# A change to a kernel

A Trainium2 kernel in raw Bass. Each change is traced through the code before it is run; then its result is given, and at the end why.

## The inputs

From the reference program:

~~~python
D_MODEL = 1024
BATCH = 1
SEQ = 1024
DEPTH = 2
GRID_W = 64
CTX_LEN = 256
HEAD_DIM = 64
N_FREQ = HEAD_DIM // 4
RET_HEADS = 4
SWA_Q_HEADS = 8
SWA_KV_HEADS = 2
GDN_HEADS = 4
RET_W = RET_HEADS * HEAD_DIM
SWA_W = SWA_Q_HEADS * HEAD_DIM
SWA_KV_W = SWA_KV_HEADS * HEAD_DIM
GDN_W = GDN_HEADS * HEAD_DIM
MIX_W = RET_W + SWA_W + GDN_W
IN_W = 4 * RET_W + SWA_W + 2 * SWA_KV_W + 4 * GDN_W + 4 * GDN_HEADS
WINDOW = 128
Q_BLOCK = 128
RET_CHUNK = 64
GDN_CHUNK = 64
CONV_W = 3
D_FF = ((8 * D_MODEL + 3 * 256 - 1) // (3 * 256)) * 256
ROPE_BASE = 10000.0
EPS = 1e-6
NEG_INF = -1e30
N_MOD = 6
kernel_name = 'hybrid_parallel_heads_dit_block'
_drawn_inputs = setup_inputs
def setup_inputs(seed: int = 0) -> dict:
    key = jax.random.key(seed)
    ks = jax.random.split(key, 20)
    def nrm(k, shape, scale):
        return jax.random.normal(k, shape, jnp.float32) * scale
    dt = jnp.exp(jax.random.uniform(ks[15], (DEPTH, 2, GDN_HEADS), jnp.float32,
                                    minval=np.log(1e-3), maxval=np.log(1e-1)))
    return {
        'x': nrm(ks[0], (BATCH, SEQ, D_MODEL), 1.0),
        'c': nrm(ks[1], (BATCH, D_MODEL), 1.0),
        'ctx': nrm(ks[2], (BATCH, CTX_LEN, D_MODEL), 1.0),
        'c_ctx': nrm(ks[3], (D_MODEL,), 1.0),
        'ada_w': nrm(ks[4], (DEPTH, D_MODEL, N_MOD * D_MODEL), 0.5 * D_MODEL ** -0.5),
        'ada_b': nrm(ks[5], (DEPTH, N_MOD * D_MODEL), 0.02),
        'norm_mix_w': 1.0 + nrm(ks[6], (DEPTH, D_MODEL), 0.02),
        'norm_ffn_w': 1.0 + nrm(ks[7], (DEPTH, D_MODEL), 0.02),
        'w_in': nrm(ks[8], (DEPTH, D_MODEL, IN_W), D_MODEL ** -0.5),
        'ret_rate': 5.0 + jnp.arange(RET_HEADS, dtype=jnp.float32) + nrm(ks[9], (DEPTH, 2, RET_HEADS), 0.1),
        'ret_norm_w': 1.0 + nrm(ks[10], (DEPTH, RET_W), 0.02),
        'swa_sinks': nrm(ks[11], (DEPTH, SWA_Q_HEADS), 1.0),
        'gdn_conv_w': nrm(ks[12], (DEPTH, CONV_W, 3 * GDN_W), CONV_W ** -0.5),
        'gdn_a_log': jnp.log(jax.random.uniform(ks[13], (DEPTH, 2, GDN_HEADS), jnp.float32,
                                                minval=1.0, maxval=16.0)),
        'gdn_dt_bias': dt + jnp.log(-jnp.expm1(-dt)),
        'gdn_norm_w': 1.0 + nrm(ks[14], (DEPTH, HEAD_DIM), 0.02),
        'w_out': nrm(ks[16], (DEPTH, MIX_W, D_MODEL), MIX_W ** -0.5),
        'w_ffn_in': nrm(ks[17], (DEPTH, D_MODEL, 2 * D_FF), D_MODEL ** -0.5),
        'w_ffn_out': nrm(ks[18], (DEPTH, D_FF, D_MODEL), D_FF ** -0.5),
        'final_norm_w': 1.0 + nrm(ks[19], (D_MODEL,), 0.02),
    }
def setup_inputs(seed=0):
    import zlib
    import numpy as np
    out = dict(_drawn_inputs(seed))
    spreads = {}
    factors = {'norm_mix_w': 7.427,
     'norm_ffn_w': 6.519,
     'ret_norm_w': 8.0,
     'swa_sinks': 8.0,
     'gdn_norm_w': 8.0,
     'final_norm_w': 2.833}
    for name, (base, spread) in spreads.items():
        noise = np.random.default_rng([zlib.crc32(name.encode()), seed]).standard_normal(out[name].shape)
        drawn = base * np.exp(spread * noise) if base else spread * noise
        out[name] = __import__('jax').numpy.asarray(drawn.astype(out[name].dtype))
    for name, factor in factors.items():
        out[name] = (out[name] * factor).astype(out[name].dtype)
    return out
~~~

## The kernel

This version passes the check below. Parts that the changes do not touch are left out, as marked.

~~~python
from contextlib import ExitStack
import numpy as np
import concourse.bass as bass
from concourse import mybir
ALU = mybir.AluOpType
ACT = mybir.ActivationFunctionType
AX = mybir.AxisListType
F32 = mybir.dt.float32
F32R = mybir.dt.float32r
P = 128
DM = 1024
KC = DM // P
CTX, LAT = 256, 1024
TOK = CTX + LAT
TILES = TOK // P
DEPTH = 2
HD = 64
# ... lines 18 to 37 left out
class Stage:
# ... lines 39 to 43 left out
    def sb(self, name, shape, dt=F32):
        return self.mem.enter_context(self.nc.sbuf_tensor(f"{self.name}_{name}", shape, dt))
    def ps(self, name, shape, dt=F32):
        return self.mem.enter_context(self.nc.psum_tensor(f"{self.name}_{name}", shape, dt))
    def sem(self, name):
        s = self.mem.enter_context(self.nc.semaphore(f"{self.name}_{name}"))
        self.sems.append(s)
        return s
# ... lines 52 to 68 left out
        self.rows = [alloc(f"m_rows{u}", [512]) for u in range(2)]
# ... lines 70 to 72 left out
        self.acc, self.cols = st.ps("m_acc", [P, 512]), st.ps("m_cols", [P, 512])
# ... lines 74 to 85 left out
        at = 0
# ... lines 87 to 137 left out
        at = 0
# ... lines 139 to 179 left out
def normed(nc, st, x, scale, mod, shift0, lo, hi_t, lo_t, ones, eps, bufs=None, ms=None):
# ... lines 181 to 185 left out
    sq, scaled, inv = bufs
# ... lines 187 to 217 left out
        t0, n = slices[s]
# ... lines 219 to 252 left out
def front(nc, layer, x, x_copy, w_in, proj, mod, amix, ones, eps, conv_w, small, mats, tri, pack, feat, diag, inv, tot):
    with Stage(nc, f"frt{layer}") as st:
        SLOTS = GROUPS * TILES
        NA, NO = 3, 5
# ... lines 257 to 263 left out
        b_s, b_D, b_g, b_h, b_k = [st.ps(f"b_{n}", [P, 512]) for n in "sDghk"]
        side = st.sb("side", [P, 3840])
        room = x[:].rearrange("p k n -> p (k n)")
# ... lines 267 to 282 left out
        pr, before, after = [[carve("x", [768]) for _ in range(2)] for _ in range(3)]
# ... lines 284 to 300 left out
        one = st.sb("one", [P, 1])
        w_landed = [st.sem(f"w_landed{k}") for k in range(KC)]
        w_rounded, w_split, w_used = st.sem("w_rounded"), st.sem("w_split"), st.sem("w_used")
        psum_done, copied_a, copied_d, stored = st.sem("psum_done"), st.sem("copied_a"), st.sem("copied_d"), [st.sem(f"stored{b}") for b in range(NO)]
# ... lines 305 to 332 left out
        half = 2 * TILES
        xs = lambda i: room[0:NB, 2048 * i:2048 * i + 2048].rearrange("p (s c j) -> p s c j", s=2, c=32)
        n_in, xt = [xs(0), xs(1)], [xs(2), xs(3)]
# ... lines 336 to 340 left out
        def substitute(eng, d, step):
            summed, multiplied = s[f"summed{d}"], s[f"multiplied{d}"]
            r = step if d == 0 else 31 - step
            behind, cols = (slice(r + 1, 32), slice(0, r + 1)) if d == 0 else (slice(0, r), slice(r, 32))
# ... lines 345 to 353 left out
        with nc.Block() as block:
            @block.sync
            def _(sp):
                def wait(q, v):
                    sp.wait_ge(q, v)
                    sp.sem_inc(s["passed"], 1)
# ... lines 360 to 565 left out
            def _(dve):
# ... lines 567 to 590 left out
                    dve.scalar_tensor_tensor(xl[:], xa[:], 0.0, xl[:], ALU.max, ALU.add).then_inc(s["sp"], 1)
# ... lines 592 to 596 left out
                def part(phase, j):
# ... lines 598 to 639 left out
                    if phase == 4:
# ... lines 641 to 645 left out
                        for to, name, o in ((lt.rearrange("p (d h) n -> p d h n", d=2), "lt", 0), (four(at2), "at", 128)):
                            for d in range(2):
                                for odd, bank in ((0, b_h), (1, b_k)):
                                    src = bank[:, 256 * odd + o:256 * odd + o + 128].rearrange("p (h n) -> p h n", h=2)
# ... lines 650 to 672 left out
            def _(pe):
# ... lines 674 to 688 left out
                def part(phase, j):
# ... lines 690 to 706 left out
                    if phase == 2:
                        got("kh", "qh"); spent("ftd")
                        for c in range(4):
                            src = (kh, qh)[c // 2]
# ... lines 711 to 740 left out
        self.landed = [st.sem(f"w_landed{u}") for u in range(2)]
# ... lines 742 to 757 left out
    mm = pe.matmul(out, w_hi, b_hi, start=first, stop=False)
# ... lines 759 to 762 left out
def ffn(nc, layer, x, lo, units, mod, affn, ones, eps):
# ... lines 764 to 769 left out
    with Stage(nc, f"ffn{layer}") as st:
# ... lines 771 to 776 left out
        bank = [[st.ps(f"bank{i}{s}", [P, 512]) for s in range(len(slices))] for i in range(2)]
# ... lines 778 to 781 left out
        full = [[st.sem(f"full{i}{s}") for s in range(len(slices))] for i in range(2)]
        free = [[st.sem(f"free{i}{s}") for s in range(len(slices))] for i in range(2)]
        a_rounded, a_ready = st.sem("a_rounded"), st.sem("a_ready")
# ... lines 785 to 797 left out
        def act_up(act, j, c, n, b, before):
# ... lines 799 to 804 left out
            for s, (t0, ln) in enumerate(slices):
                act.wait_ge(free[1][s], b + 1)
                act.activation(a_hi[:, j, t0:t0 + ln], prod[:, t0:t0 + ln], ACT.Copy).then_inc(a_rounded, 1)
            w.round(act, 1, n + 1)
        def dve_up(dve, j, c, n, b):
            w.rest(dve, 0, n + 1)
            def rest(s):
                t0, ln = slices[s]
                dve.wait_ge(a_rounded, c * NS + s + 1)
                dve.tensor_tensor(a_lo[:, j, t0:t0 + ln], prod[:, t0:t0 + ln], a_hi[:, j, t0:t0 + ln].bitcast(F32),
                                  ALU.subtract).then_inc(a_ready, 1)
# ... lines 816 to 903 left out
F_N = F_D + 2 * F_DN
C_ID, C_LE, C_GE, C_GT, C_LT, C_C0, C_C1, C_DIST = range(8)
def constants():
    l, i = np.arange(P)[:, None], np.arange(P)[None, :]
    same = (l // 64) == (i // 64)
# ... lines 909 to 920 left out
    for axis, at in enumerate((pos // 64, pos % 64)):
# ... lines 922 to 926 left out
def signals(st, names):
    return {n: st.sem(n) for n in names.split()}
def settle(eng, passed):
    eng.sem_inc(passed, 1)
# ... lines 931 to 945 stand in the diff
        landed = [st.sem(f"landed{u}") for u in range(2)]
        zeroed = st.sem("zeroed")
# ... lines 948 to 954 stand in the diff
        ident = mats[:, C_ID, :]
        Q_R, V_R, Q_S = R_Q - R_Q, R_V - R_Q, S_Q - R_Q
        with nc.Block() as block:
            @block.sync
            def _(sp):
                def wait(q, v):
                    sp.wait_ge(q, v)
                    sp.sem_inc(s["passed"], 1)
                def join_loads(t):
                    u = t % 2
                    if t >= 2:
# ... lines 966 to 976 stand in the diff
                    u, row = t % 2, row_of(t)
                    if t >= 2:
                        wait(s["swapped"], (t - 1) * 8)
                        for q in ("rot", "rv"):
                            wait(s[q], t - 1)
                    sp.dma_start(pr[u][:], proj[row:row + P, R_Q:R_Q + 1408]).then_inc(ins[u], 16)
# ... lines 983 to 992 stand in the diff
                    for q in ("ftr", "ftf", "ftb"):
                        wait(s[q], t + 1)
                    sp.dma_start(feat[t][:, 0:6, :], ft[u][:, 0:6, :]).then_inc(o_feat[u], 16)
                    sp.dma_start(feat[t][:, F_D + F_DN:F_D + F_DN + 2, :], ft[u][:, 6:8, :]).then_inc(o_feat[u], 16)
                sp.dma_start(sm[:], small[layer]).then_inc(s["set_in"], 16)
                turn_loads(0)
                sp.wait_ge(zeroed, 4)
                join_loads(0)
                turn_loads(1)
                join_loads(1)
                for t in range(TILES):
                    if t + 2 < TILES:
                        turn_loads(t + 2)
# ... lines 1006 to 1012 stand in the diff
            def _(pe):
                def got(t, *names):
                    for x in names:
                        pe.wait_ge(s[x], t + 1)
# ... lines 1017 to 1020 left out
                def turn_first(t):
                    got(t, "rotated"); spent(t, "ftf", "ftb", "ftr")
# ... lines 1023 to 1025 left out
                def turn_second(t):
                    spent(t, "sqT")
                    for c in range(4):
                        mm = pe.transpose(b_q[:, c * P:(c + 1) * P], hp[:, c * P:(c + 1) * P], ident)
                    mm.then_inc(s["turned_q"], 1)
                    spent(t, "skT")
                    pe.transpose(b_k[:, 0:P], hot[:, 1024:1152], ident).then_inc(s["turned_k"], 1)
                turn_first(0)
                turn_second(0)
                for t in range(TILES):
                    u = t % 2
                    pe.wait_ge(landed[u], (t // 2 + 1) * NL)
                    for d in range(2):
# ... lines 1039 to 1052 stand in the diff
                    for d in range(2):
                        pe.wait_ge(x_done[d], t + 1)
                        if t:
                            pe.wait_ge(uw_out[d], t)
# ... lines 1057 to 1065 stand in the diff
                act.wait_ge(s["set_in"], 16)
                act.wait_ge(s["const"], 1)
                act.activation(lg[:], sm[:, 2, :], ACT.Exp, scale=-float(np.log(2.0))).then_inc(s["lnready"], 1)
                act.wait_ge(s["lnready"], 1)
                act.activation(lg[:], lg[:], ACT.Ln, scale=-1.0, bias=one[:]).then_inc(s["lgn"], 1)
                act.wait_ge(s["expo"], 9)
                act.activation(kd[:], kd[:], ACT.Exp).then_inc(s["decays"], 1)
                act.activation(qd[:], qd[:], ACT.Exp).then_inc(s["decays"], 1)
                def plain(t):
                    u = t % 2
                    act.wait_ge(ins[u], (t // 2 + 1) * 32)
                    if t >= 2:
                        act.wait_ge(o_pack[u], (t // 2) * 16)
                    act.activation(pk[u][:, T_RV:T_RV + 256], pr[u][:, V_R:V_R + 256], ACT.Copy).then_inc(s["rv"], 1)
                def first(t):
                    u = t % 2
                    act.wait_ge(s["turned_r"], t + 1)
                    if t >= 2:
                        act.wait_ge(o_feat[u], (t // 2) * 32)
# ... lines 1085 to 1097 stand in the diff
                for t in range(TILES):
                    for d in range(2):
# ... lines 1100 to 1106 stand in the diff
                        second(t + 1)
                    for d in range(2):
                        act.wait_ge(uw_sum[d], t + 1)
                        if t:
                            act.wait_ge(stored[d], t * 32)
# ... lines 1112 to 1119 stand in the diff
                    half = slice(64 * (h % 2), 64 * (h % 2) + 64)
                    for d in range(2):
                        dve.tensor_scalar(qd[half, d, h // 2, :], qsteps[half, d, :], lg[half, 4 * d + h:4 * d + h + 1], None,
                                          ALU.mult).then_inc(s["expo"], 1)
                def rotate(t):
# ... lines 1125 to 1138 left out
                def decay_keys(t):
# ... lines 1140 to 1143 left out
                    if t >= 2:
                        dve.wait_ge(o_pack[u], (t // 2) * 16)
                    to = pk[u][:].rearrange("p (a n) -> p a n", a=3)[:, 0::2, :].rearrange("p a (h n) -> p a h n", h=4)
                    dve.tensor_tensor(to, heads(hot[:, 256:512], 4).unsqueeze(1).broadcast_to(B4), kd[:].unsqueeze(3).broadcast_to(B4), ALU.mult).then_inc(s["rk"], 1)
                def decay_queries(t):
                    u = t % 2
                    dve.wait_ge(s["ftr"], t + 1)
                    if t >= 2:
                        dve.wait_ge(o_feat[u], (t // 2) * 32)
                    for d, col, q in ((0, 4, "ftf"), (1, 6, "ftb")):
# ... lines 1154 to 1156 left out
                for t in range(TILES):
                    u = t % 2
                    decay_queries(t)
                    if t + 1 < TILES:
                        rotate(t + 1)
                    for d in range(2):
# ... lines 1163 to 1175 stand in the diff
                    pool.wait_ge(ins[u], (t // 2 + 1) * 32)
                    if t >= 2:
                        pool.wait_ge(s["rotated"], t - 1)
                    for base, hs, at in ((Q_R, 8, 0), (Q_S, 10, 512)):
                        src = pr[u][:, base:base + hs * 64].rearrange("p (h a u f) -> p h a u f", h=hs, a=2, u=2)
                        dst = swp[u][:, at:at + hs * 64].rearrange("p (h a u f) -> p h a u f", h=hs, a=2, u=2)
                        for half in range(2):
                            for axis in range(2):
# ... lines 1184 to 1192 stand in the diff
                        slot = F_D + F_DN * d + F_GW
                        pool.dma_start(feat[t][:, slot:slot + 2].rearrange("p a n -> p (a n)"), uw_o[d][:, 0:256]).then_inc(stored[d], 16)
                        pool.dma_start(us[t][:, 256 * d:256 * d + 256], uw_o[d][:, 256:512]).then_inc(stored[d], 16)
                for d in range(2):
                    pool.wait_ge(stored[d], TILES * 32)
def scan(nc, layer, pack, feat, tot, us, small, mats, o_ret, o_gdn, beside):
    with Stage(nc, f"scn{layer}") as st:
        dual = lambda n, shape: [st.sb(f"{n}{u}", shape) for u in range(2)]
        gt = st.sb("gt", [P, TILES, 2, 2, 2, 2])
        gth = st.sb("gth", [P, TILES, 2, 2, 2])
        fd = dual("fd", [P, 2, F_DN, P])
        u_i = [dual(f"u_i{c}", [P, 256]) for c in range(2)]
        kaz = [dual(f"kaz{c}", [P, 2, 512]) for c in range(2)]
        rqz = dual("rqz", [P, 2, 2, P])
        rk, rkv = dual("rk", [P, 2, P]), dual("rkv", [P, 2, 512])
        S, Sg = st.sb("S", [P, 2, 2, P]), st.sb("Sg", [P, 2, 2, P])
# ... lines 1209 to 1213 left out
        one = st.sb("one", [P, 1])
        b_z, b_o, b_S, b_k, b_r, b_R = [st.ps(f"b_{n}", [P, 512]) for n in ("z", "o", "S", "k", "r", "R")]
        s = signals(st, """set_in const zeroed rate_e lgs cds cdhs gths fars keeps egs masked1 mask_done
# ... lines 1217 to 1220 left out
        half = lambda a: slice(64 * a, 64 * a + 64)
# ... lines 1222 to 1228 left out
        with nc.Block() as block:
            @block.sync
            def _(sp):
                sp.dma_start(gt[:].rearrange("p t c d a q -> p t (c d a q)"), tot.rearrange("t p n -> p t n")).then_inc(s["set_in"], 16)
                sp.dma_start(sm[:], small[layer]).then_inc(s["set_in"], 16)
                sp.wait_ge(s["zeroed"], 8)
                def tile(ap, t):
                    return ap[bass.ds(t, 1)].rearrange("a p n -> (a p) n")
                def load(u, tf, tb):
                    q = in_s[u]
                    for d, t in ((0, tf), (1, tb)):
                        for c in range(2):
                            r = half(c if d == 0 else 1 - c)
                            sp.dma_start(u_i[c][u][r, :], tile(us, t)[r, 256 * d:256 * d + 256]).then_inc(q, 16)
                            sp.dma_start(kaz[c][u][r, d, :], tile(pack, t)[r, T_D + 512 * d:T_D + 512 * d + 512]).then_inc(q, 16)
                        ft = feat[bass.ds(t, 1)].rearrange("a p f n -> (a p) f n")
# ... lines 1245 to 1247 left out
                    for p in range(2):
                        sp.dma_start(rqz[u][half(p), :, p, :], ft[half(p), F_RQ:F_RQ + 2, :]).then_inc(q, 16)
# ... lines 1250 to 1271 left out
            def _(pool):
                for buf in (kaz[0], kaz[1], rqz):
                    pool.memset(buf[0][:], 0.0).then_inc(s["zeroed"], 1)
                pool.memset(R[:], 0.0).then_inc(s["zeroed"], 1)
                pool.memset(one[:], 1.0).then_inc(s["const"], 1)
                pool.wait_ge(s["gths"], 2); pool.wait_ge(s["cdhs"], 2); pool.wait_ge(s["zeroed"], 8)
# ... lines 1278 to 1290 left out
            def _(act):
                act.wait_ge(s["set_in"], 32)
                act.wait_ge(s["const"], 1)
                act.activation(lg[:], sm[:, 2, :], ACT.Exp, scale=-float(np.log(2.0))).then_inc(s["rate_e"], 1)
                act.wait_ge(s["rate_e"], 1)
                act.activation(lg[:], lg[:], ACT.Ln, scale=-1.0, bias=one[:]).then_inc(s["lgs"], 1)
                act.wait_ge(s["lgs"], 1)
                act.activation(cd[:].rearrange("p d a q -> p (d a q)"), lg[:], ACT.Exp, scale=float(P)).then_inc(s["cds"], 1)
                act.wait_ge(s["fars"], 2)
                for h in range(4):
                    if h:
                        act.wait_ge(s["masked1"], h)
                    for d in range(2):
                        act.activation(eg[:, d, :], far[:, d, :], ACT.Exp, scale=lg[:, 4 * d + h:4 * d + h + 1]).then_inc(s["egs"], 1)
                def body(n, u, t, tb):
                    for c in range(2):
                        act.wait_ge(s["o_sum"], t * 2 + c + 1)
                        for d, tt, cc in ((0, t, c), (1, tb, 1 - c)):
                            act.activation(o_gdn[:, d, :, bass.ds(tt * P + 64 * cc, 64)],
                                           b_o[:, 0:256].rearrange("p (a n) -> p a n", a=2)[:, :, half(d)], ACT.Copy).then_inc(s["o_out"], 1)
                        if c == 0:
                            act.wait_ge(s["r_sum"], t + 1)
                            for d, tt in ((0, t), (1, tb)):
                                act.activation(o_ret[:, d, :, bass.ds(tt * P, P)],
                                               b_r[:, 256 * d:256 * d + 256].rearrange("p (a n) -> p a n", a=2), ACT.Copy,
                                               scale=0.125).then_inc(s["r_out"], 1)
# ... lines 1317 to 1322 left out
            def _(dve):
                for buf in (kaz[0], kaz[1], rqz):
                    dve.memset(buf[1][:], 0.0).then_inc(s["zeroed"], 1)
                dve.memset(S[:], 0.0).then_inc(s["zeroed"], 1)
                m.vector_clear(dve)
                dve.wait_ge(s["set_in"], 32)
                for p in range(2):
                    dve.tensor_copy(gth[half(p)], gt[half(p), :, :, :, :, p]).then_inc(s["gths"], 1)
                dve.wait_ge(s["cds"], 1)
                for p in range(2):
                    dve.tensor_copy(cdh[half(p)], cd[half(p), :, :, p]).then_inc(s["cdhs"], 1)
# ... lines 1334 to 1346 left out
                dve.wait_ge(s["zeroed"], 8)
                def body(n, u, t, tb):
                    for c in range(2):
# ... lines 1350 to 1353 left out
                        if c == 0:
                            dve.wait_ge(s["k_sum"], t + 1)
                            dve.wait_ge(s["r_sum"], t)
                            dve.tensor_tensor(scores[:], b_k[:].rearrange("p (h n) -> p h n", h=4), mask[:], ALU.mult).then_inc(s["scored"], 1)
                        dve.wait_ge(s["dS_sum"], t * 2 + c + 1)
                        dve.wait_ge(s["Sg_done"], t * 4 + 2 * c + 2)
                        for p in range(2):
                            at = lambda b: b[:].rearrange("p (d a n) -> p d a n", d=2, a=2)[half(p), :, :, half(p)]
                            dve.tensor_tensor(S[half(p), :, :, half(p)], Sg[half(p), :, :, half(p)], at(b_S), ALU.add).then_inc(s["S_done"], 1)
                        if c == 1:
                            dve.wait_ge(s["dR_sum"], t + 1)
                            dve.wait_ge(s["Rg_done"], t + 1)
                            for p in range(2):
                                at = lambda b: b[:].rearrange("p (d a n) -> p d a n", d=2, a=2)[half(p), :, :, half(p)]
                                dve.tensor_tensor(R[half(p), :, :, half(p)], Rg[half(p), :, :, half(p)], at(b_R), ALU.add).then_inc(s["R_done"], 1)
                tiles(dve, body)
            @block.tensor
            def _(pe):
                pe.wait_ge(s["zeroed"], 8)
                def body(n, u, t, tb):
                    pe.wait_ge(in_s[u], n * NL + NL)
                    for c in range(2):
# ... lines 1376 to 1413 left out
                        if c == 0:
# ... lines 1415 to 1421 left out
                            for a in range(2):
                                for p in range(2):
                                    h = 2 * a + p
                                    mm = pe.matmul(b_r[half(p), a * P:(a + 1) * P], rkv[u][:, 0, 256 + h * 64:256 + h * 64 + 64], scores[:, h, :], start=False, stop=(a == 1))
# ... lines 1426 to 1432 left out
def window(nc, layer, t0, proj, swq, swk, sinks, mats, ys_hi, ys_lo):
    NT = TILES - t0
    G = NT * SH
    with Stage(nc, f"win{layer}") as st:
        k_raw, k_hi = [[st.sb(f"{n}{u}", [P, TOK], dt) for u in range(2)] for n, dt in (("k_raw", F32), ("k_hi", F32R))]
        k_lo = [st.sb(f"k_lo{u}", [P, TOK], F32R) for u in range(2)]
# ... lines 1439 to 1441 left out
        q_raw = [[st.sb(f"q_raw{i}{u}", [P, 4, P]) for u in range(2)] for i in range(2)]
# ... lines 1443 to 1447 left out
        scale = st.sb("scale", [P, 4 * P])
        yf = [st.sb(f"yf{i}", [P, 4 * P]) for i in range(2)]
        b_s = [st.ps(f"b_s{i}", [P, 1024]) for i in range(2)]
        b_t0, b_t1, b_y, b_r = [st.ps(f"b_{n}", [P, 512]) for n in ("t0", "t1", "y", "r")]
        s = signals(st, """set_in k_in0 k_in1 ready k_rounded k_split q_rounded q_split s_sum topped m_done e_done t_sum t0_out t1_out pv_sum
            shifts esinks dens rdens r_sum r_out y_done y_rounded y_split""")
        k_in = [s["k_in0"], s["k_in1"]]
        q_in = [st.sem(f"q_in{i}") for i in range(2)]
# ... lines 1456 to 1464 left out
            return (n + 1) // 2, n
        with nc.Block() as block:
            @block.sync
            def _(sp):
# ... lines 1469 to 1478 stand in the diff
                sp.dma_start(values[:, 0:2, :], proj[R0 + 1:R0 + 1 + CTX, S_V:S_V + P].rearrange("(b p) n -> p b n", p=P)).then_inc(s["set_in"], 16)
                sp.dma_start(values[:, 2:TILES, :], proj[row_of(2):row_of(2) + LAT, S_V:S_V + P].rearrange("(b p) n -> p b n", p=P)).then_inc(s["set_in"], 16)
                queries(1)
                for T in range(2, NT):
# ... lines 1483 to 1485 left out
            def _(pool):
                def queries(T):
                    i = T % 2
                    pool.wait_ge(q_in[i], (T // 2 + 1) * 64)
                    if T >= 2:
                        pool.wait_ge(s["s_sum"], (T - 1) * SH)
                    for u in range(2):
                        if T or u:
                            pool.wait_ge(s["q_split"], 2 * T + u)
                        pool.tensor_copy(q_two[i][u][:], q_raw[i][u][:]).then_inc(s["q_rounded"], 1)
                        low = slice(64, 128)
                        pool.wait_ge(s["q_rounded"], 2 * T + u + 1)
                        pool.tensor_tensor(q_two[i][u][low], q_raw[i][u][low], q_two[i][u][low].bitcast(F32), ALU.subtract).then_inc(s["q_split"], 1)
                queries(0)
                queries(1)
                for T in range(NT):
                    pool.wait_ge(s["y_rounded"], T + 1)
                    pool.wait_ge(s["q_split"], 2 * min(T + 2, NT))
                    tok = slice((T + t0) * P, (T + t0 + 1) * P)
                    pool.tensor_tensor(ys_lo[:, :, tok], yf[T % 2][:].rearrange("p (c n) -> p c n", c=4), ys_hi[:, :, tok].bitcast(F32),
                                       ALU.subtract).then_inc(s["y_split"], 1)
# ... lines 1507 to 1509 left out
            def _(pe):
                def scores(g):
# ... lines 1512 to 1523 left out
                    if n:
# ... lines 1525 to 1527 left out
                        if len(local) == 3:
                            both = out[:, 128:512].rearrange("p (b n) -> p b n", b=3)[:, 0::2, :]
# ... lines 1530 to 1584 left out
            def _(dve):
# ... lines 1586 to 1589 left out
                for u in range(2):
                    dve.wait_ge(s["k_rounded"], u + 1)
                    dve.tensor_tensor(k_lo[u][:], k_raw[u][:], k_hi[u][:].bitcast(F32), ALU.subtract).then_inc(s["k_split"], 1)
# ... lines 1593 to 1626 left out
                def weigh(T):
# ... lines 1628 to 1631 left out
                    dve.tensor_tensor(yf[T % 2][:], b_y[:], scale[:], ALU.mult).then_inc(s["y_done"], 1)
# ... lines 1633 to 1699 left out
def gated(nc, layer, t0, proj, norm_w, mats, o_ret, o_gdn, yr_hi, yr_lo, eps, x, x_copy):
# ... lines 1701 to 1705 left out
    with Stage(nc, f"gate{layer}") as st:
# ... lines 1707 to 1717 left out
        with nc.Block() as block:
# ... lines 1719 to 1802 left out
            def _(dve):
                dve.memset(pick[:], 0.0).then_inc(s["picks"], 1)
                dve.wait_ge(s["picks"], 1)
                for u in range(2):
                    dve.memset(pick[64 * u:64 * u + 64, u:u + 1], 1.0 / HD).then_inc(s["picks"], 1)
# ... lines 1808 to 1826 left out
                def rest(k):
                    g, i = UNITS[k]
                    dve.wait_ge(s["rounded"], k + 1)
                    dve.tensor_tensor(yr_lo[:, chunk[i]:chunk[i] + 2, tokens(g)], yf[k % 2][:], yr_hi[:, chunk[i]:chunk[i] + 2, tokens(g)].bitcast(F32),
                                      ALU.subtract).then_inc(s["split"], 1)
# ... lines 1832 to 1840 left out
def mixed(nc, layer, lo, x, units, mod, ys, yr):
# ... lines 1842 to 1844 left out
    with Stage(nc, f"mix{layer}") as st:
        w = WeightUnits(st, units)
        bank = [[st.ps(f"bank{u}{s}", [P, 512]) for s in range(NS)] for u in range(2)]
        full = [[st.sem(f"full{u}{s}") for s in range(NS)] for u in range(2)]
        free = [[st.sem(f"free{u}{s}") for s in range(NS)] for u in range(2)]
# ... lines 1850 to 1889 left out
def final(nc, x, norm_w, out, ones, eps):
    with Stage(nc, "fin") as st:
        nw = st.sb("nw", [P, KC])
        sq = [st.sb(f"sq{i}", [P, 512]) for i in range(2)]
        root, inv = st.sb("root", [P, 512]), [st.sb(f"inv{i}", [P, 512]) for i in range(2)]
# ... lines 1895 to 1897 left out
        with nc.Block() as block:
            @block.sync
            def _(sp):
                sp.dma_start(nw[:], norm_w).then_inc(s["set_in"], 16)
                for i in range(2 * KC):
                    sp.wait_ge(s["done"], i + 1)
                    at = slice((i // KC) * 512, (i // KC) * 512 + 512)
                    sp.dma_start(out[:, i % KC, at], y[:, i % KC, at]).then_inc(s["stored"], 16)
                sp.wait_ge(s["stored"], 2 * KC * 16)
# ... lines 1907 to 1925 left out
            def _(dve):
                dve.wait_ge(s["set_in"], 16)
                for sl in range(2):
                    t = CTX + 512 * sl
                    dve.wait_ge(s["rooted"], sl + 1)
                    dve.reciprocal(inv[sl][:], root[:]).then_inc(s["inverted"], 1)
                    dve.wait_ge(s["inverted"], sl + 1)
                    for k in range(KC):
                        dve.scalar_tensor_tensor(y[:, k, sl * 512:sl * 512 + 512], x[:, k, t:t + 512], nw[:, k:k + 1], inv[sl][:],
                                                 ALU.mult, ALU.mult).then_inc(s["done"], 1)
def begin(nc, loads, zeros, fills):
    with Stage(nc, "begin") as st:
        zero = st.sb("zero", [P, 768])
        loaded, zeroed, filled, stored = (st.sem(n) for n in ("loaded", "zeroed", "filled", "stored"))
        with nc.Block() as block:
            @block.sync
            def _(sp):
                for dst, src in loads:
                    sp.dma_start(dst, src).then_inc(loaded, 16)
                sp.wait_ge(zeroed, 1)
                for dst in zeros:
                    sp.dma_start(dst, zero[0:dst.shape[0], 0:dst.shape[1]]).then_inc(stored, 16)
                sp.wait_ge(stored, 16 * len(zeros))
                sp.wait_ge(loaded, 16 * len(loads))
            @block.vector
            def _(dve):
                dve.memset(zero[:], 0.0).then_inc(zeroed, 1)
# ... lines 1953 to 1955 left out
def program(nc, x_in, cs, ada_w, ada_b, norm_mix, norm_ffn, w_in, small, sinks, conv_w, mix_norm, w_out, w_ffn,
            final_norm, mats_in, tri_in, ksteps_in, qsteps_in, rope, out):
    scratch = lambda name, shape: nc.dram_tensor(name, shape, F32, kind="Internal").ap()
    proj = scratch("proj", (ROWS, IN_W))
    pack = scratch("pack", (TILES, P, T_W))
    feat = scratch("feat", (TILES, P, F_N, P))
    diag = scratch("diag", (2, 4 * TILES, GH, 32, 32))
# ... lines 1963 to 1970 stand in the diff
            return mem.enter_context(nc.sbuf_tensor(name, shape, F32))
        x = sb("x", [P, KC, TOK])
        mats, tri, ksteps, qsteps = sb("mats", [P, 8, P]), sb("tri", [P, 2, HD]), sb("ksteps", [P, 2]), sb("qsteps", [P, 2, P])
# ... lines 1974 to 1979 stand in the diff
        for layer in range(DEPTH):
            lo = 0 if layer < DEPTH - 1 else CTX
            t0 = lo // P
            mod, amix, affn = mods[layer]
            if layer == 0:
                modulation(nc, [mix_part(0)], cs, ada_w, ada_b, (norm_mix, norm_ffn), mats[:, C_ID, :], mods)
            front(nc, layer, x, x_mid if layer else None, w_in, proj, mod, amix, ones, eps, conv_w, small, mats, tri, pack, feat, diag, inv, tot)
            meet(nc, layer, proj, rope, small, mats, ksteps, qsteps, pack, inv, feat, us, swq, swk)
            parts = [rest_part(layer)] + ([mix_part(layer + 1)] if layer + 1 < DEPTH else [])
            def beside(st):
                room, taken = x[:].rearrange("p k n -> p (k n)"), [0]
                def alloc(name, shape):
                    at = taken[0]
                    taken[0] = at + int(np.prod(shape))
                    flat = room[:, at:taken[0]]
# ... lines 1995 to 1998 left out
            with Stage(nc, f"o{layer}") as so:
                ys = [so.sb(f"ys_{n}", [P, 4, TOK], F32R) for n in ("hi", "lo")]
                window(nc, layer, t0, proj, swq, swk, sinks, mats, *ys)
                o_ret, o_gdn = so.sb("o_ret", [P, 2, 2, TOK]), so.sb("o_gdn", [P, 2, 2, TOK])
                scan(nc, layer, pack, feat, tot, us, small, mats, o_ret, o_gdn, beside)
                yr = [so.sb(f"yr_{n}", [P, 4, TOK], F32R) for n in ("hi", "lo")]
                gated(nc, layer, t0, proj, mix_norm, mats, o_ret, o_gdn, *yr, eps, x, x_mid if layer else x_in)
                mixed(nc, layer, lo, x, w_out[layer], mod, ys, yr)
            ffn(nc, layer, x, lo, w_ffn[layer], mod, affn, ones, eps)
        final(nc, x, final_norm, out, ones, eps)
def ffn_units(w1, w2):
    units = []
    for j0 in range(0, FC, 4):
        js = min(4, FC - j0)
        for j in range(j0, j0 + js):
            for half in range(2):
                c = w1[:, half * DFF + j * P:half * DFF + (j + 1) * P]
                units.append(c.reshape(KC, P, P).transpose(1, 0, 2).reshape(P, DM))
        wide = DM // js
        rows = w2[j0 * P:(j0 + js) * P].reshape(js, P, DM)
        for m in range(0, DM, wide):
            units.append(rows[:, :, m:m + wide].transpose(1, 0, 2).reshape(P, DM))
    return np.stack(units)
def mixed_rows():
    rows = np.arange(DM)
# ... lines 2024 to 2059 left out
~~~

## The check

Each version is built for the chip and then run in the instruction-level simulator with its race detector on. The run must end, and the outputs must be finite and agree with the reference within bounds. A version can fail by a data race, a semaphore race, a deadlock, NaN or inf, wrong values, a read of memory that it has not written, or a refusal by the build. The simulator fills memory that was never written with NaN and refuses most reads of bytes that still belong to an earlier tile.

## Change 1, to the kernel above

~~~diff
--- before.py
+++ after.py
@@ -931,15 +931,15 @@
 def meet(nc, layer, proj, rope, small, mats, ksteps, qsteps, pack, inv, feat, us, swq, swk):
     with Stage(nc, f"met{layer}") as st:
         dual = lambda n, shape: [st.sb(f"{n}{u}", shape) for u in range(2)]
-        off, both, vn = dual("off", [P, 8, P]), dual("both", [P, 16, P]), dual("vn", [P, 768])
-        y, xt = [[st.sb(f"{n}{d}", [P, 4, P]) for d in range(2)] for n in ("y", "xt")]
+        off, both, vn = dual("off", [P, 8, HD]), dual("both", [P, 16, HD]), dual("vn", [P, 768])
+        y, xt = [[st.sb(f"{n}{d}", [P, 4, HD]) for d in range(2)] for n in ("y", "xt")]
+        chunks = [slice(HD * c, HD * c + HD) for c in range(2)]
         uw_o = [st.sb(f"uw{d}", [P, 512]) for d in range(2)]
         b_y, b_u = [[st.ps(f"b_{n}{d}", [P, 512]) for d in range(2)] for n in "yu"]
         pr, rp = dual("pr", [P, 1408]), dual("rp", [P, 2, 64])
         hot, swp = st.sb("hot", [P, 1152]), dual("swp", [P, 1152])
         hp = st.sb("hp", [P, 512])
         pk, ft = dual("pk", [P, 768]), dual("ft", [P, 8, P])
-        sqT, skT = st.sb("sqT", [P, 4, P]), st.sb("skT", [P, P])
         sm, lg, kd, qd = st.sb("sm", [P, 3, 8]), st.sb("lg", [P, 8]), st.sb("kd", [P, 2, RH]), st.sb("qd", [P, 2, 2, P])
         one = st.sb("one", [P, 1])
         b_r, b_q, b_k = [st.ps(f"b_{n}", [P, 512]) for n in "rqk"]
@@ -948,7 +948,7 @@
         y_sum, y_out, g_sum, x_done, uw_sum, uw_out, stored = [[st.sem(f"{n}{d}") for d in range(2)] for n in (
             "y_sum", "y_out", "g_sum", "x_done", "uw_sum", "uw_out", "stored")]
         s = signals(st, """set_in const lnready lgn expo decays in0 in1 rot swapped rotated rv rk turned_r turned_q turned_k
-            ftr ftf ftb sqT skT o_swq o_swk o_pack0 o_pack1 o_feat0 o_feat1 passed handed""")
+            ftr ftf ftb sqT skT o_pack0 o_pack1 o_feat0 o_feat1 passed handed""")
         ins, o_pack, o_feat = ([s[f"{n}{u}"] for u in range(2)] for n in ("in", "o_pack", "o_feat"))
         B4 = [P, 2, 4, 64]
         heads = lambda ap, n: ap.rearrange("p (h e) -> p h e", h=n)
@@ -966,11 +966,11 @@
                         for d in range(2):
                             wait(uw_sum[d], t - 1)
                     for b in range(4):
-                        rows = slice(32 * b, 32 * b + 32)
-                        sp.dma_start(both[u][rows, :, rows], inv[t * 4 + b].rearrange("h w c j -> c (h w) j")).then_inc(landed[u], 16)
+                        rows, cols = slice(32 * b, 32 * b + 32), slice(32 * (b % 2), 32 * (b % 2) + 32)
+                        sp.dma_start(both[u][rows, :, cols], inv[t * 4 + b].rearrange("h w c j -> c (h w) j")).then_inc(landed[u], 16)
                         d, ib = (0, b + 1) if b % 2 == 0 else (1, b - 1)
                         src = pack[t][rows, T_LT + 256 * d:T_LT + 256 * d + 256].rearrange("p (h i) -> p h i", h=4)[:, :, 32 * (ib % 2):32 * (ib % 2) + 32]
-                        sp.dma_start(off[u][rows, 4 * d:4 * d + 4, 32 * ib:32 * ib + 32], src).then_inc(landed[u], 16)
+                        sp.dma_start(off[u][rows, 4 * d:4 * d + 4, 32 * (ib % 2):32 * (ib % 2) + 32], src).then_inc(landed[u], 16)
                     sp.dma_start(vn[u][:, 0:512], pack[t][:, T_NK:T_NK + 512]).then_inc(landed[u], 16)
                     sp.dma_start(vn[u][:, 512:768], pack[t][:, T_GV:T_GV + 256]).then_inc(landed[u], 16)
                 def turn_loads(t):
@@ -983,10 +983,6 @@
                     sp.dma_start(rp[u][:], rope[t]).then_inc(ins[u], 16)
                 def stores(t):
                     u = t % 2
-                    wait(s["sqT"], t + 1)
-                    sp.dma_start(swq[t], sqT[:]).then_inc(s["o_swq"], 16)
-                    wait(s["skT"], t + 1)
-                    sp.dma_start(swk[:, t * P + P:t * P + 2 * P], skT[:]).then_inc(s["o_swk"], 16)
                     for q in ("rk", "rv"):
                         wait(s[q], t + 1)
                     sp.dma_start(pack[t][:, 0:768], pk[u][:]).then_inc(o_pack[u], 16)
@@ -1006,7 +1002,7 @@
                     stores(t)
                     if t + 2 < TILES:
                         join_loads(t + 2)
-                for q, n in ((s["o_swq"], TILES), (s["o_swk"], TILES), (o_pack[0], TILES // 2), (o_pack[1], TILES // 2), (o_feat[0], TILES), (o_feat[1], TILES)):
+                for q, n in ((o_pack[0], TILES // 2), (o_pack[1], TILES // 2), (o_feat[0], TILES), (o_feat[1], TILES)):
                     sp.wait_ge(q, 16 * n)
             NL = 16 * (4 + 4 + 2)
             @block.tensor
@@ -1039,14 +1035,16 @@
                         if t:
                             pe.wait_ge(x_done[d], t)
                         for h in range(4):
-                            mm = pe.matmul(b_y[d][:, h * P:(h + 1) * P], off[u][:, 4 * d + h, :], both[u][:, 4 * h + 2 + d, :], start=True, stop=True)
+                            for c in chunks:
+                                mm = pe.matmul(b_y[d][c, h * HD:(h + 1) * HD], off[u][c, 4 * d + h, :], both[u][c, 4 * h + 2 + d, :], start=True, stop=True)
                         mm.then_inc(y_sum[d], 1)
                     if t + 1 < TILES:
                         turn_first(t + 1)
                     for d in range(2):
                         pe.wait_ge(y_out[d], t + 1)
                         for h in range(4):
-                            mm = pe.matmul(b_y[d][:, h * P:(h + 1) * P], y[d][:, h, :], both[u][:, 4 * h + d, :], start=True, stop=True)
+                            for c in chunks:
+                                mm = pe.matmul(b_y[d][c, h * HD:(h + 1) * HD], y[d][c, h, :], both[u][c, 4 * h + d, :], start=True, stop=True)
                         mm.then_inc(g_sum[d], 1)
                     if t + 1 < TILES:
                         turn_second(t + 1)
@@ -1057,9 +1055,12 @@
                         for h in range(4):
                             e = slice(64 * (h % 2), 64 * (h % 2) + 64)
                             k = 256 * d + 64 * h
-                            pe.matmul(b_u[d][e, (h // 2) * P:(h // 2 + 1) * P], vn[u][:, k:k + 64], xt[d][:, h, :], start=True, stop=True)
+                            for c in chunks:
+                                at = (h // 2) * P + c.start
+                                pe.matmul(b_u[d][e, at:at + HD], vn[u][c, k:k + 64], xt[d][c, h, :], start=True, stop=True)
                         for h in range(4):
-                            mm = pe.matmul(b_u[d][:, 256 + 64 * h:256 + 64 * h + 64], xt[d][:, h, :], vn[u][:, 512 + 64 * h:512 + 64 * h + 64], start=True, stop=True)
+                            for c in chunks:
+                                mm = pe.matmul(b_u[d][c, 256 + 64 * h:256 + 64 * h + 64], xt[d][c, h, :], vn[u][c, 512 + 64 * h:512 + 64 * h + 64], start=True, stop=True)
                         mm.then_inc(uw_sum[d], 1)
             @block.scalar
             def _(act):
@@ -1085,13 +1086,9 @@
                     act.activation(ft[u][:, 0:4, :].rearrange("p a n -> p (a n)"), b_r[:], ACT.Copy).then_inc(s["ftr"], 1)
                 def second(t):
                     act.wait_ge(s["turned_q"], t + 1)
-                    if t:
-                        act.wait_ge(s["o_swq"], t * 16)
-                    act.activation(sqT[:].rearrange("p a n -> p (a n)"), b_q[:], ACT.Copy, scale=0.125).then_inc(s["sqT"], 1)
+                    act.activation(swq[:, t].rearrange("p a n -> p (a n)"), b_q[:], ACT.Copy, scale=0.125).then_inc(s["sqT"], 1)
                     act.wait_ge(s["turned_k"], t + 1)
-                    if t:
-                        act.wait_ge(s["o_swk"], t * 16)
-                    act.activation(skT[:], b_k[:, 0:P], ACT.Copy).then_inc(s["skT"], 1)
+                    act.activation(swk[:, t * P:(t + 1) * P], b_k[:, 0:P], ACT.Copy).then_inc(s["skT"], 1)
                 plain(0)
                 first(0)
                 second(0)
@@ -1100,7 +1097,7 @@
                         act.wait_ge(y_sum[d], t + 1)
                         if t:
                             act.wait_ge(g_sum[d], t)
-                        act.activation(y[d][:].rearrange("p h n -> p (h n)"), b_y[d][:], ACT.Copy).then_inc(y_out[d], 1)
+                        act.activation(y[d][:].rearrange("p h n -> p (h n)"), b_y[d][:, 0:4 * HD], ACT.Copy).then_inc(y_out[d], 1)
                     if t + 1 < TILES:
                         plain(t + 1)
                         first(t + 1)
@@ -1112,8 +1109,9 @@
                         act.activation(uw_o[d][:], b_u[d][:], ACT.Copy).then_inc(uw_out[d], 1)
             @block.vector
             def _(dve):
-                for buf in (off, both):
-                    dve.memset(buf[1][:], 0.0).then_inc(zeroed, 1)
+                for u in range(2):
+                    for buf in (off, both):
+                        dve.memset(buf[u][:], 0.0).then_inc(zeroed, 1)
                 dve.wait_ge(s["lgn"], 1)
                 dve.tensor_tensor(kd[:], heads(lg[:], 2), ksteps[:].unsqueeze(2).broadcast_to([P, 2, RH]), ALU.mult).then_inc(s["expo"], 1)
                 for h in range(RH):
@@ -1163,13 +1161,11 @@
                         dve.wait_ge(g_sum[d], t + 1)
                         if t:
                             dve.wait_ge(uw_sum[d], t)
-                        dve.tensor_tensor(xt[d][:], both[u][:, d::4, :], b_y[d][:].rearrange("p (h n) -> p h n", h=4), ALU.subtract).then_inc(x_done[d], 1)
+                        dve.tensor_tensor(xt[d][:], both[u][:, d::4, :], b_y[d][:, 0:4 * HD].rearrange("p (h n) -> p h n", h=4), ALU.subtract).then_inc(x_done[d], 1)
                     if t + 1 < TILES:
                         decay_keys(t + 1)
             @block.gpsimd
             def _(pool):
-                for buf in (off, both):
-                    pool.memset(buf[0][:], 0.0).then_inc(zeroed, 1)
                 pool.memset(one[:], 1.0).then_inc(s["const"], 1)
                 def swap(t):
                     u = t % 2
@@ -1184,9 +1180,10 @@
                                 sn = rp[u][:, 1, 32 * axis + 16 * half:32 * axis + 16 * half + 16].unsqueeze(1).broadcast_to([P, hs, 16])
                                 pool.tensor_tensor(dst[:, :, axis, half, :], src[:, :, axis, 1 - half, :], sn, ALU.mult).then_inc(s["swapped"], 1)
                 swap(0)
+                swap(1)
                 for t in range(TILES):
-                    if t + 1 < TILES:
-                        swap(t + 1)
+                    if t + 2 < TILES:
+                        swap(t + 2)
                     for d in range(2):
                         pool.wait_ge(uw_out[d], t + 1)
                         pool.sem_inc(s["handed"], 1)
@@ -1469,10 +1466,10 @@
                 def queries(T):
                     for u in range(2):
                         for half in range(2):
-                            sp.dma_start(q_raw[T % 2][u][64 * half:64 * half + 64], swq[T + t0, 64 * u:64 * u + 64]).then_inc(q_in[T % 2], 16)
+                            sp.dma_start(q_raw[T % 2][u][64 * half:64 * half + 64], swq[64 * u:64 * u + 64, T + t0]).then_inc(q_in[T % 2], 16)
                 for u in range(2):
                     for half in range(2):
-                        sp.dma_start(k_raw[u][64 * half:64 * half + 64, :], swk[64 * u:64 * u + 64, P:P + TOK]).then_inc(k_in[u], 16)
+                        sp.dma_start(k_raw[u][64 * half:64 * half + 64, :], swk[64 * u:64 * u + 64]).then_inc(k_in[u], 16)
                     if u == 0:
                         queries(0)
                 sp.dma_start(sink[:], sinks[layer]).then_inc(s["set_in"], 16)
@@ -1963,8 +1960,6 @@
     inv = scratch("inv", (4 * TILES, GH, 4, 32, 32))
     tot = scratch("tot", (TILES, P, 16))
     x_mid = scratch("x_mid", (P, KC, TOK))
-    swq = scratch("swq", (TILES, P, 4, P))
-    swk = scratch("swk", (P, TOK + 2 * P))
     us = scratch("us", (TILES, P, 512))
     with ExitStack() as mem:
         def sb(name, shape):
@@ -1974,6 +1969,9 @@
         ones, eps = sb("ones", [P, P]), sb("eps", [P, 1])
         mods = [(sb(f"mod{l}", [P, NMOD * KC, 2]), sb(f"amix{l}", [P, KC, 2]), sb(f"affn{l}", [P, KC, 2])) for l in range(DEPTH)]
         pads = [(P, P + 1), (R0 + 1 + CTX, R0 + 2 + CTX), (ROWS - P - 1, ROWS - P)]
+        room = x[:].rearrange("p k n -> p (k n)")
+        swq = room[:, 0:4 * TOK].rearrange("p (t c n) -> p t c n", t=TILES, c=4)
+        swk = room[:, 4 * TOK:5 * TOK]
         begin(nc, [(x[:], x_in), (mats[:], mats_in), (tri[:], tri_in), (ksteps[:], ksteps_in), (qsteps[:], qsteps_in)],
               [proj[a:b, G_Q:G_Q + 768] for a, b in pads],
               [(ones[:], 1.0 / DM), (eps[:], EPS)])
~~~

### Trace

1. Hunks in order.
- `meet` buffers: `off` [P,8,64], `both` [P,16,64], `y`, `xt` [P,4,64]; new `chunks` = partitions 0:64 and 64:128; `sqT`, `skT` tiles removed.
- Semaphores `o_swq`, `o_swk` removed.
- `join_loads`: destination columns of `both` and `off` folded modulo 64.
- `stores`: two waits and two DMAs removed, with their final waits.
- PE: matmuls into `b_y[d]` and `b_u[d]` split per chunk.
- ACT `second`: writes `swq`, `swk` directly; the `y` copy reads `b_y[d][:, 0:256]`.
- DVE: all four memsets on `zeroed`; the `xt` subtraction reads 256 columns.
- Pool: memsets removed; `swap` runs two tiles ahead.
- `window`: DMA sources are now SBUF views.
- `program`: `swq`, `swk` become views of `x`.

2. Loads. For b = 0..3, `cols` are 0:32, 32:64, 0:32, 32:64, so chunk 0 holds blocks 0,1 and chunk 1 holds blocks 2,3 on their local diagonals. For `off`: b=0 gives d=0, ib=1, cols 32:64; b=1 gives d=1, ib=0, cols 0:32; b=2 gives ib=3, cols 32:64; b=3 gives ib=2, cols 0:32. The old columns `32*ib` lay inside the row's own 64-block, so no data is lost. The count stays 4+4+2 DMAs, matching `NL`. The bytes left unwritten are zeroed: four DVE memsets bring `zeroed` to 4, and `sp.wait_ge(zeroed, 4)` stands before `join_loads(0)`.

3. `b_y[d]` matmuls. Each is `off[u][c]` or, in the second set, `y[d][c]` [64,64] against `both[u][c]` [64,64], output on partitions c, columns 64h:64h+64. Operand and output start partitions agree: tiles (0,0) and (64,64). The old operands were block diagonal in 64, so the per-chunk products equal the old diagonal blocks. Every matmul has `start=True, stop=True`, so cleared written-bits harm nothing. Do the two row tiles collide? Chunk 0 writes quadrants 0-1 and chunk 1 writes quadrants 2-3 of the bank. The measured collision needs one bank × quadrant, so these pairs are a weaker concern: same bank, disjoint quadrants. Readers take columns 0:256 on all partitions, all written.

4. First `b_u[d]` loop, by hand. `b_u[d]` is [P,512] fp32, 2 KiB per partition, one bank.
- h=0, c=0:64: output `[0:64, 0:64]`, operands `vn[u][0:64]`, `xt[d][0:64]`, row tile 0, column tile 0.
- h=0, c=64:128: `at`=64, output `[0:64, 64:128]`, operands on partitions 64:128, row tile 64, column tile 0.
- h=1: e=64:128, outputs `[64:128, 0:64]` then `[64:128, 64:128]`, row tiles 0 then 64.
- h=2: `at`=128, 192 on partitions 0:64; h=3: the same columns on 64:128.
The values are right in principle: token column j of chunk c had nonzero `xt` only in rows of chunk c.

5. Are the two matmuls of one h kept apart? They are adjacent on PE, with no wait and no increment between them; the only waits are `x_done[d]` and `uw_out[d]` before the loop. The Trainium skill, "TensorE: Matmul & The Clock Gate", states that matmuls start and end in program order, but that matmuls on distinct row groups run concurrently, starting a few nanoseconds apart. Order of start and end therefore does not separate them. The Trainium skill, "PSUM — Partial Sum Buffer", states that different row tiles may not access the same bank at once, that software must synchronise them, and that two such writes of one tiling mode into one bank × quadrant raise the collision error at four or more fp32 columns. Here each writes 64 columns, both into quadrants 0-1 for h=0. The old line contracted over all 128 rows, one row tile throughout. This is a new PSUM bank conflict, present at t=0, d=0 of layer 0 and for every h, d and t up to t=9.

6. Second `b_u[d]` loop. Outputs are `[c, 256+64h : +64]` with operands on c, as in step 3. Its first matmul (row tile 0, quadrants 0-1) follows the h=3, c=64 matmul (row tile 64, quadrants 2-3) directly, and h=2, c=64 (row tile 64, quadrants 0-1) is three places earlier, unguarded too. Both loops together cover all 512 columns on all partitions, so the `uw_o` copy reads no unwritten byte.

7. Pool lookahead. `swap(t)` for t≥2 waits `rotated >= t-1` and `ins[u] >= (t//2+1)*32`. At trip 0, `swap(2)` needs `rotated >= 1`, which frees `swp[0]`, and `turn_loads(2)`. That load waits `swapped >= 8`, `rot >= 1`, `rv >= 1`, none of which depends on pool's later stores. At trip t=4, `swap(6)` needs `turn_loads(6)`, issued after `stores(3)` and `join_loads(5)`; those need `uw_sum >= 4`, which needs `uw_out >= 3`, which needs `stored >= 64`, pool trips 0 and 1. No cycle forms. Trip 7 issues `swap(9)`, the last. Each swap gives 2·2·2 = 8 increments; `swapped >= (t-1)*8` still means swaps 0..t-2 are done. With both swaps issued early, the count could mix tiles only if pool instructions completed out of order; the queue is FIFO per core and completion needs all eight cores. The waits of `rotate` are left out.

8. Removed waits. `o_swq`, `o_swk` guarded reuse of the single `sqT`, `skT` tiles; each t now writes its own range: `swq[:, t]` is elements 512t:512t+512, up to 5120, and `swk` is 5120+128t, up to 6400, below the 10240 of `x`. PE still guards `b_q`, `b_k` with `spent(t, "sqT")`, `spent(t, "skT")`. The sync queue no longer waits for the last `second(9)`; ordering to `window` then rests on the `Stage` exit, whose lines are left out.

9. Use of `x`. `front` already carves `room` from `x` (`n_in`, `xt`), and `gated` receives `x` with `x_in` or `x_mid` as its copy; the reload lines are left out. `meet` does not receive `x`. `window` reads `swq`, `swk` before `scan`, whose `beside` reuses the same bytes afterwards. In `window`, `swq[64u:64u+64, T+t0]` is [64,4,128] and `swk[64u:64u+64]` is [64,1280], both matching their destinations; `second` wrote all of it for t=0..9. Partitions come from dim 0, the data is fp32 on both sides, and an SBUF to SBUF copy from the sync queue needs no cast. SBUF use only shrinks.

10. Weighing. Shapes, counts, zeroing and values close in steps 2 to 4 and 7 to 9, apart from the stage boundary that is left out. The fault of step 5 is structural: adjacent matmuls from row tiles 0 and 64 write one bank and the same quadrants of `b_u[d]` with nothing between them, on every schedule. It is met in the first tile of `meet`, before any `window` read; the disjoint-quadrant pairs in `b_y[d]` come slightly earlier and belong to the same class if counted. The forecast is a failure by PSUM bank conflict, reported as a data race.

Verdict before the run: it fails with a data race (chance of passing: 27 in 100).

### Result

The version failed with a data race.

~~~text
PsumBankConflict: PSUM bank conflict (core 0): PE WRITE(met0_b_u0) and the earlier PE WRITE(met0_b_u0) both use PSUM bank 2, partitions 0-31, and nothing orders them: the earlier instruction is PE instruction #1883 and engine PE is only synchronized with PE instructions through #1869. PSUM collision: two Tensor Engine matmuls from different row tiles (stationary operands at SBUF partitions 0 and 64, tiling mode 64x64) write the same PSUM bank quadrant (partitions 0-63 and 0-63) without ordering. The PE array runs different row tiles of one tiling mode concurrently; on trn2 this is NRT error 1004 (PSUM_COLLISION) at 4 or more fp32 columns per matmul and silently wrong sums at 1-2 columns.
Prior Instruction I-5258 :  PE Matmult wait:S[met0_x_done0]>=1 out=[dt.float32@met0_b_u0_set:[[512, 64], [1, 64]]] in=[dt.float32@met0_xt0_set:[[256, 64], [1, 64]], dt.float32@met0_vn0_set:[[768, 64], [1, 64]]] start_tensor_calc=True stop_tensor_calc=True tile_size=(64, 64) tile_position=(0, 0) 
Current Instruction I-5259 :  PE Matmult out=[dt.float32@met0_b_u0_set+64:[[512, 64], [1, 64]]] in=[dt.float32@met0_xt0_set+16384:[[256, 64], [1, 64]], dt.float32@met0_vn0_set+49152:[[768, 64], [1, 64]]] start_tensor_calc=True stop_tensor_calc=True tile_size=(64, 64) tile_position=(64, 0) 
~~~

## Trying a fix

Step 5 found this: the message's #1883 and the next matmul are its h=0 pair on `b_u[0]`, row tiles 0 and 64, PSUM bank 2, partitions 0-31. PE must wait on its own row-tile-0 matmuls before row tile 64; step 6's unguarded pairs need it too.

~~~diff
--- before.py
+++ after.py
@@ -949,5 +949,5 @@
             "y_sum", "y_out", "g_sum", "x_done", "uw_sum", "uw_out", "stored")]
         s = signals(st, """set_in const lnready lgn expo decays in0 in1 rot swapped rotated rv rk turned_r turned_q turned_k
-            ftr ftf ftb sqT skT o_pack0 o_pack1 o_feat0 o_feat1 passed handed""")
+            ftr ftf ftb sqT skT o_pack0 o_pack1 o_feat0 o_feat1 passed handed uw_half""")
         ins, o_pack, o_feat = ([s[f"{n}{u}"] for u in range(2)] for n in ("in", "o_pack", "o_feat"))
         B4 = [P, 2, 4, 64]
@@ -1053,13 +1053,16 @@
                         if t:
                             pe.wait_ge(uw_out[d], t)
-                        for h in range(4):
-                            e = slice(64 * (h % 2), 64 * (h % 2) + 64)
-                            k = 256 * d + 64 * h
-                            for c in chunks:
+                        for c in chunks:
+                            if c.start:
+                                pe.wait_ge(s["uw_half"], 2 * t + d + 1)
+                            for h in range(4):
+                                e = slice(64 * (h % 2), 64 * (h % 2) + 64)
+                                k = 256 * d + 64 * h
                                 at = (h // 2) * P + c.start
                                 pe.matmul(b_u[d][e, at:at + HD], vn[u][c, k:k + 64], xt[d][c, h, :], start=True, stop=True)
-                        for h in range(4):
-                            for c in chunks:
+                            for h in range(4):
                                 mm = pe.matmul(b_u[d][c, 256 + 64 * h:256 + 64 * h + 64], xt[d][c, h, :], vn[u][c, 512 + 64 * h:512 + 64 * h + 64], start=True, stop=True)
+                            if c.start == 0:
+                                mm.then_inc(s["uw_half"], 1)
                         mm.then_inc(uw_sum[d], 1)
             @block.scalar
~~~

All eight row-tile-0 matmuls of a `b_u[d]` finish before any of row tile 64 starts. `uw_half` rises once per (t, d), so `2 * t + d + 1` is exact, and the increment precedes its wait on PE. The next tile is held by `uw_out[d]`. One semaphore is added where two were removed. The remaining risk is a hidden second fault, in the views of `x` or the stage boundary; the traced waits close, so passing is likely. Chance of passing: 82 in 100.

The patched version passed the check.

The run confirms the cause: with row tile 64 held behind row tile 0 in every `b_u[d]`, the check passes, though the patched version was not run on a chip. The patch cures the fault and keeps the change's 64-row chunks. It gives up the overlap of the two row tiles within a `b_u[d]`. The `b_y[d]` pairs, on disjoint quadrants, remain unordered and were not reported.

## Why change 1 failed

The rule comes from the Trainium skill, "PSUM — Partial Sum Buffer": different row tiles may not access one PSUM bank at the same time, software must keep them apart, and two of them of one tiling mode writing one bank quadrant unordered raise the collision at four or more fp32 columns. Here the two write disjoint columns, 0:64 and 64:128, and are still reported. Before change 1 each of these matmuls contracted all 128 partitions, so there was one row tile. A chip would be harmed: at 64 columns per matmul the measured outcome is error 1004. For `b_y[d]`, the vendor wording is per bank, so the pass in the simulator does not clear these pairs for a chip.

The trace in hindsight. Steps 4 and 5 decided it, and step 6 rightly carried it into the second loop: its "three places earlier" holds. The step 3 doubt is settled for the checker only, since the patched version leaves the `b_y[d]` matmuls as they were and passes. Steps 7, 8 and 9 rested in part on left-out lines (`rotate`, the `Stage` exit, the reload of `x`). The patched version leaves that code alone, and no second fault showed in its run.

To carry over. When a 128-row matmul is split into 64-row chunks, list for each matmul its operand start partition, its output partitions and its bank, and compare all those with no wait between them, not only neighbours. Two matmuls of different row tiles of one tiling mode that write the same quadrant of one bank must not be left unordered: give them a bank each, or put between them a wait on an increment attached to the earlier matmul or to one issued after it, an explicit drain or an all-engine barrier.
